# A change to a kernel

A Trainium2 kernel in Tile for eight cores. Each change is traced through the code before it is run; then its result is given, and at the end why.

## The inputs

From the reference program:

~~~python
D_MODEL = 1024
BATCH = 1
SEQ = 2048
DEPTH = 1
SB_HEADS = 8
SB_HEAD_DIM = 64
SB_WIDTH = SB_HEADS * SB_HEAD_DIM
SB_BLOCK = 128
DN_HEADS = 4
DN_HEAD_DIM = 128
DN_WIDTH = DN_HEADS * DN_HEAD_DIM
DN_CHUNK = 64
CONV_WIDTH = 4
MIX_WIDTH = SB_WIDTH + DN_WIDTH
IN_WIDTH = 3 * SB_WIDTH + 4 * DN_WIDTH + 2 * DN_HEADS
D_FF = 4 * D_MODEL
N_MOD = 6
EPS = 1e-6
kernel_name = "stickbreak_gdn_hybrid_adaln"
_drawn_inputs = setup_float32
def setup_float32(seed: int = 0) -> dict:
    key = jax.random.key(0)
    ks = jax.random.split(key, 20)
    f32 = jnp.float32
    x = jax.random.normal(ks[0], (BATCH, SEQ, D_MODEL), f32)
    c = jax.random.normal(ks[1], (BATCH, D_MODEL), f32)
    w_ada = jax.random.normal(ks[2], (DEPTH, D_MODEL, N_MOD * D_MODEL), f32) * (0.5 * D_MODEL ** -0.5)
    b_ada = jax.random.normal(ks[3], (DEPTH, N_MOD * D_MODEL), f32) * 0.01
    norm_mix = 1.0 + 0.02 * jax.random.normal(ks[4], (DEPTH, D_MODEL), f32)
    norm_mlp = 1.0 + 0.02 * jax.random.normal(ks[5], (DEPTH, D_MODEL), f32)
    w_in = jax.random.normal(ks[6], (DEPTH, D_MODEL, IN_WIDTH), f32) * D_MODEL ** -0.5
    sb_q_norm = 1.0 + 0.02 * jax.random.normal(ks[7], (DEPTH, SB_HEAD_DIM), f32)
    sb_k_norm = 1.0 + 0.02 * jax.random.normal(ks[8], (DEPTH, SB_HEAD_DIM), f32)
    conv_w = jax.random.normal(ks[9], (DEPTH, CONV_WIDTH, 3 * DN_WIDTH), f32) * CONV_WIDTH ** -0.5
    a_log = jnp.log(jax.random.uniform(ks[10], (DEPTH, DN_HEADS), f32, 1.0, 16.0))
    dt = jnp.exp(jax.random.uniform(ks[11], (DEPTH, DN_HEADS), f32, np.log(1e-3), np.log(1e-1)))
    dt_bias = dt + jnp.log(-jnp.expm1(-dt))
    dn_out_norm = 1.0 + 0.02 * jax.random.normal(ks[12], (DEPTH, DN_HEAD_DIM), f32)
    w_out = jax.random.normal(ks[13], (DEPTH, MIX_WIDTH, D_MODEL), f32) * MIX_WIDTH ** -0.5
    w_ff1 = jax.random.normal(ks[14], (DEPTH, D_MODEL, D_FF), f32) * D_MODEL ** -0.5
    w_ff2 = jax.random.normal(ks[15], (DEPTH, D_FF, D_MODEL), f32) * D_FF ** -0.5
    return {"x": x, "c": c, "w_ada": w_ada, "b_ada": b_ada, "norm_mix": norm_mix,
            "norm_mlp": norm_mlp, "w_in": w_in, "sb_q_norm": sb_q_norm, "sb_k_norm": sb_k_norm,
            "conv_w": conv_w, "a_log": a_log, "dt_bias": dt_bias, "dn_out_norm": dn_out_norm,
            "w_out": w_out, "w_ff1": w_ff1, "w_ff2": w_ff2}
def setup_float32(seed=0):
    import zlib
    import numpy as np
    out = dict(_drawn_inputs(seed))
    spreads = {}
    factors = {'b_ada': 3.541,
     'norm_mix': 8.0,
     'norm_mlp': 6.284,
     'sb_q_norm': 8.0,
     'sb_k_norm': 8.0,
     'a_log': 3.101,
     'dn_out_norm': 8.0}
    for name, (base, spread) in spreads.items():
        noise = np.random.default_rng([zlib.crc32(name.encode()), seed]).standard_normal(out[name].shape)
        drawn = base * np.exp(spread * noise) if base else spread * noise
        out[name] = __import__('jax').numpy.asarray(drawn.astype(out[name].dtype))
    for name, factor in factors.items():
        out[name] = (out[name] * factor).astype(out[name].dtype)
    return out
def setup_inputs():
    return {k: jnp.asarray(v).astype(jnp.bfloat16) for k, v in setup_float32(0).items()}
~~~

## The kernel

This version passes the check below. Parts that the changes do not touch are left out, as marked.

~~~python
from contextlib import ExitStack
import numpy as np
import ml_dtypes
import concourse.bass as bass
from concourse import mybir
BF = mybir.dt.bfloat16
F32 = mybir.dt.float32
AF = mybir.ActivationFunctionType
OP = mybir.AluOpType
ALL = [list(range(8))]
P = 128
EPS = 1e-6
DBG = None
def input_shard_spec():
    ax = ("core_a", "core_b", "hbm")
    return {"x": (None, ax, None)}
def _consts():
    i = np.arange(P)
    r, c = i[:, None], i[None, :]
    bf = {
        "ident": (r == c),
        "blk64": (r // 64 == c // 64),
# ... lines 23 to 37 left out
def kernel(tc, ins, outs):
    nc = tc.nc
    V, S, G, T_ = nc.vector, nc.scalar, nc.gpsimd, nc.tensor
    pid = nc.partition_id()
# ... lines 42 to 44 left out
    out = outs[0]
    def dbg(name, ap):
        if DBG is not None:
            DBG(nc, name, ap)
# ... lines 49 to 57 left out
    pc = es.enter_context(tc.tile_pool(name="pc", bufs=1))
    psum = es.enter_context(tc.tile_pool(name="psum", bufs=4, space=bass.MemoryType.PSUM))
    def mm(shape, dt=F32):
        return psum.tile(shape, dt, tag="mm", name="mm", bufs=4)
    nacc = [0]
    def acc(shape, dt=F32, s=None):
        if s is None:
            s = nacc[0] % 2
            nacc[0] += 1
        return psum.tile(shape, dt, tag="acc%d" % s, name="acc", bufs=2)
    SY = nc.sync
    xs = pc.tile([P, 2, 1024], BF, name="xs")
    cT = pc.tile([P, 8], BF, name="cT")
    cb = pc.tile([P, len(bn), P], BF, name="cb")
    cf = pc.tile([P, len(fn), P], F32, name="cf")
    pt = pc.tile([P, 4], F32, name="pt")
    bT = pc.tile([P, 6], BF, name="bT")
    nmT = pc.tile([P, 16], BF, name="nmT")
    gq = pc.tile([P, 1], BF, name="gq")
    cw = pc.tile([P, 3, 4], BF, name="cw")
    al = pc.tile([P, 2], BF, name="al")
    gon = pc.tile([P, 1], BF, name="gon")
    mid = ExitStack()
    gd = mid.enter_context(tc.tile_pool(name="gd", bufs=1))
    wk = mid.enter_context(tc.tile_pool(name="wk", bufs=3))
    gb = mid.enter_context(tc.tile_pool(name="gb", bufs=1))
    dr = es.enter_context(tc.tile_pool(name="dr", bufs=1, space=bass.MemoryType.DRAM))
    late = ExitStack()
    ph = late.enter_context(tc.tile_pool(name="ph", bufs=1, side="right"))
    early = ExitStack()
    p0 = early.enter_context(tc.tile_pool(name="p0", bufs=1, side="right"))
    wae = p0.tile([P, 8, 256], BF, name="wae")
    W0 = ph.tile([P, 8, 322], BF, name="W0")
    W1 = ph.tile([P, 8, 384], BF, name="W1")
    onesr = pc.tile([1, 512], BF, name="onesr")
    nc.vector.memset(onesr[:], 1.0)
    ab8 = ph.tile([P, 8, 8], BF, name="ab8")
    B = {k: cb[:, i, :] for i, k in enumerate(bn)}
    FC = {k: cf[:, i, :] for i, k in enumerate(fn)}
    par0, par1 = pt[:, 0:1], pt[:, 1:2]
    wi = ins["w_in"][0, :, :].rearrange("(k p) c -> p k c", p=P)
    wa_v = ins["w_ada"][0, :, :].rearrange("(k p) c -> p k c", p=P)
    def wseg(w, d, s, n):
        SY.dma_start(out=w[:, :, d:d + n], in_=wi[:, :, bass.ds(s, n)], allow_slow_non_contiguous=True)
    SY.dma_start(out=cT[:], in_=ins["c"][0, :].rearrange("(k p) -> p k", p=P), allow_slow_non_contiguous=True)
    SY.dma_start(out=xs[:, 0, :], in_=ins["x"][0, 0:P, :])
    SY.dma_start(out=wae[:], in_=wa_v[:, :, bass.ds(pid * 256, 256)])
    SY.dma_start(out=xs[:, 1, :], in_=ins["x"][0, P:2 * P, :])
    S.preload_act_table_set("natural_log_exp_and_others")
    SY.dma_start(out=cb[:, 0:2, :], in_=cb_d[:, 0:2 * P].rearrange("p (n c) -> p n c", c=P))
    SY.dma_start(out=bT[:, 0:2], in_=ins["b_ada"][0, bass.ds(pid * 256, 256)].rearrange("(k p) -> p k", p=P), allow_slow_non_contiguous=True)
    SY.dma_start(out=nmT[:, 0:8], in_=ins["norm_mix"][0, :].rearrange("(k p) -> p k", p=P), allow_slow_non_contiguous=True)
    wseg(W0, 128, 1024 + pid * 64, 64)
    SY.dma_start(out=ab8[:], in_=wi[:, :, 3584:3592], allow_slow_non_contiguous=True)
    SY.dma_start(out=pt[:], in_=pt_d[bass.ds(pid, 1), :, :].rearrange("a p c -> (a p) c"))
    SY.dma_start(out=gq[0:64, :], in_=ins["sb_q_norm"][0, :].rearrange("(p o) -> p o", o=1))
    SY.dma_start(out=gq[64:128, :], in_=ins["sb_k_norm"][0, :].rearrange("(p o) -> p o", o=1))
# ... lines 115 to 117 left out
    def loads_b():
        for g in (1, 0, 2):
            SY.dma_start(out=cw[:, g, :], in_=ins["conv_w"][0, :, bass.ds(g * 512 + hd * 128, 128)].rearrange("t p -> p t"), allow_slow_non_contiguous=True)
        SY.dma_start(out=al[:, 0:1], in_=ins["a_log"][0:1, bass.ds(hd, 1)].to_broadcast([P, 1]))
        SY.dma_start(out=al[:, 1:2], in_=ins["dt_bias"][0:1, bass.ds(hd, 1)].to_broadcast([P, 1]))
        SY.dma_start(out=cf[:], in_=cf_d[:, :].rearrange("p (n c) -> p n c", c=P))
        SY.dma_start(out=cb[:, 2:, :], in_=cb_d[:, 2 * P:].rearrange("p (n c) -> p n c", c=P))
        for i, g in enumerate((0, 2, 3)):
            wseg(W1, 128 * i, 1536 + 512 * g + hd * 128, 128)
        SY.dma_start(out=gon[:], in_=ins["dn_out_norm"][0, :].rearrange("(p o) -> p o", o=1))
        SY.dma_start(out=bT[:, 2:6], in_=ins["b_ada"][0, bass.ds(2048 + pid * 512, 512)].rearrange("(k p) -> p k", p=P), allow_slow_non_contiguous=True)
        SY.dma_start(out=nmT[:, 8:16], in_=ins["norm_mlp"][0, :].rearrange("(k p) -> p k", p=P), allow_slow_non_contiguous=True)
    epsb = pc.tile([P, 1], F32, name="epsb")
    V.memset(epsb[:], EPS)
    one1 = pc.tile([P, 1], F32, name="one1")
    V.memset(one1[:], 1.0)
    def sigm(o, i):
        V.tensor_scalar(o, i, -1.0, 80.0, OP.mult, OP.min)
        S.activation(o, o, AF.Exp)
        V.tensor_scalar(o, o, 1.0, None, OP.add)
        V.reciprocal(o, o)
    es.enter_context(tc.manual_schedule(engines={mybir.EngineType.Activation}))
    start_order = es.enter_context(ExitStack())
    start_order.enter_context(tc.manual_schedule(engines={mybir.EngineType.Activation, mybir.EngineType.Pool}))
    cs32 = pc.tile([P, 8], F32, name="cs32")
    scv = pc.tile([P, 8], BF, name="scv")
    sigm(cs32[:], cT[:])
    V.tensor_tensor(scv[:], cs32[:], cT[:], OP.mult)
    ss = pc.tile([P, 2], F32, name="ss")
    rx = pc.tile([P, 2], F32, name="rx")
    xn = p0.tile([P, 2, 1024], BF, name="xn")
    for t in range(2):
        S.activation(xn[:, t, :], xs[:, t, :], AF.Square, accum_out=ss[:, t:t + 1])
        S.activation(rx[:, t:t + 1], ss[:, t:t + 1], AF.Ln, bias=epsb[:], scale=1.0 / 1024)
        S.activation(rx[:, t:t + 1], rx[:, t:t + 1], AF.Exp, scale=-0.5)
    def modvec(w, n, b0, nm, pool=None):
        mps = (pool or mm)([P, n])
        for i in range(n):
            for k in range(8):
                T_.matmul(mps[:, i:i + 1], w[:, k, i * P:(i + 1) * P], scv[:, k:k + 1], start=k == 0, stop=k == 7)
        ml_ = pc.tile([P, n], F32, name=nm + "l")
        V.tensor_tensor(ml_[:], mps[:], bT[:, b0:b0 + n], OP.add)
        return ml_, pc.tile([P, 8, n], F32, name=nm)
    mEl, mET = modvec(wae, 2, 0, "mE")
    xTs = []
    for t in range(2):
        V.tensor_scalar(xn[:, t, :], xs[:, t, :], rx[:, t:t + 1], None, OP.mult)
        tp = mm([P, 8, P], BF)
        for k in range(8):
            T_.transpose(tp[:, k, :], xn[:, t, k * P:(k + 1) * P], B["ident"])
        xT = p0.tile([P, 8, P], BF, name="xT%d" % t)
        V.tensor_copy(xT[:, 0:4, :], tp[:, 0:4, :])
        S.activation(xT[:, 4:8, :], tp[:, 4:8, :], AF.Copy)
        xTs.append(xT)
    hT = [ph.tile([P, 8, 8, P], BF, name="hT%d" % t) for t in range(2)]
    with tc.collective(replica_groups=ALL, shared_outs=[mET[:], hT[0][:], hT[1][:]], sems=3, stream="x0") as cc:
        for i, (dst, src) in enumerate(((mET, mEl), (hT[0], xTs[0]), (hT[1], xTs[1]))):
            d = dst[:] if i == 0 else dst[:].rearrange("p r k t -> p r (k t)")
            f = src[:] if i == 0 else src[:].rearrange("p k t -> p (k t)")
            inc = cc.remote_dma_broadcast_einops(d, f, remote_sem=cc.sems[i], repeat="R p f -> S p R f")
            cc.wait_inc(cc.sems[i], inc, acquire=[dst[:]])
    V.tensor_copy(cb[:, 2, 0:1], hT[0][:, 0, 0, 0:1])
    V.tensor_copy(cf[:, 0, 0:1], hT[0][:, 0, 0, 0:1])
    V.tensor_copy(W1[:, 0, 0:1], hT[0][:, 0, 0, 0:1])
    for g in range(3):
        V.tensor_copy(cw[:, g, 0:1], xTs[1][:, 0, 0:1])
    V.tensor_copy(al[:, 0:1], xTs[1][:, 0, 0:1])
    loads_b()
    mE = mET[:].rearrange("p a b -> p (a b)")
    am = pc.tile([P, 16], F32, name="am")
    V.tensor_copy(W0[:, :, 192:193], ab8[:, :, bass.ds(hd, 1)])
    V.tensor_copy(W0[:, :, 193:194], ab8[:, :, bass.ds(hd + 4, 1)])
    start_pe = es.enter_context(ExitStack())
    start_pe.enter_context(tc.manual_schedule(engines={mybir.EngineType.Activation, mybir.EngineType.Pool, mybir.EngineType.PE}))
    dum = acc([P, 512])
    for i in range(16):
        T_.matmul(dum[:], xTs[1][:, i % 8, :], xTs[1][:, 0:4, :], start=True, stop=True)
    shb = pc.tile([P, 8], BF, name="shb")
    V.tensor_copy(shb[:], mE[:, 0:8])
    V.scalar_tensor_tensor(am[:, 0:8], mE[:, 8:16], 1.0, nmT[:, 0:8], OP.add, OP.mult)
    bps = mm([P, 260])
    for k in range(8):
        T_.matmul(bps[0:1, 0:194], shb[:, k:k + 1], W0[:, k, 0:194], start=k == 0, stop=k == 7)
    for k in range(8):
        T_.matmul(bps[:, 256:257], W0[:, k, 194:322], shb[:, k:k + 1], start=k == 0, stop=k == 7)
    brow_ = pc.tile([1, 194], BF, name="brow_")
    V.tensor_copy(brow_[:], bps[0:1, 0:194])
    bcol = pc.tile([P, 4], F32, name="bcol")
    V.tensor_copy(bcol[:, 1:2], bps[:, 256:257])
    for k in range(8):
        if k % 3 == 2:
            S.activation(W0[:, k, :], W0[:, k, :], AF.Copy, scale=am[:, k:k + 1])
        else:
            V.tensor_scalar(W0[:, k, :], W0[:, k, :], am[:, k:k + 1], None, OP.mult)
    def wg(g, k):
        if g == 1:
            return W0[:, k, 194:322]
        i = {0: 0, 2: 1, 3: 2}[g]
        return W1[:, k, 128 * i:128 * i + 128]
# ... lines 217 to 219 left out
            off[q, kb] = o_
            o_ += min(512, 512 * (q + 1) - 128 * kb)
    gqs = pc.tile([P, 1], F32, name="gqs")
    qk = gd.tile([P, 2048], BF, name="qk")
    kz = gd.tile([P, 2048], BF, name="kz", tag="kz")
    G.memset(kz[64:128, :], 0.0)
    qk4 = qk[:].rearrange("p (r t c) -> p r t c", t=2, c=P)
    kz4 = kz[:].rearrange("p (r t c) -> p r t c", t=2, c=P)
    vp = gd.tile([P, 16, P], BF, name="vp")
    ab = gd.tile([P, 16, 2], F32, name="ab")
    diag = gd.tile([P, 3, 4, P], BF, name="diag", tag="diag")
    for g in (1, 0, 2):
        for t in range(4):
            G.tensor_scalar(diag[:, g, t, :], B["ident"], cw[:, g, t:t + 1], None, OP.mult)
    raw = gd.tile([P, 4, 1040], BF, name="raw", tag="raw")
    gz = gd.tile([P, 1024], BF, name="gz")
    sil = gd.tile([P, 3, 1024], BF, name="sil", tag="sil")
    gz4 = gz[:].rearrange("p (s t c) -> p s t c", t=2, c=P)
    def gdn_proj(t, gs):
        for g in gs:
            ps = acc([P, 4, P])
            for k in range(8):
                T_.matmul(ps[:], wg(g, k), hT[t][:, bass.ds(par * 4, 4), k, :],
                          start=k == 0, stop=k == 7)
            if g < 3:
                dst = raw[:, g, 8:1032].rearrange("p (s t c) -> p s t c", t=2, c=P)[:, :, t, :]
            else:
                dst = gz4[:, :, t, :]
            if g != 2:
                V.tensor_scalar(dst, ps[:], bcol[:, g:g + 1], None, OP.add)
            else:
                S.activation(dst, ps[:], AF.Identity, bias=bcol[:, g:g + 1])
    def a_proj(t, g):
        ps = acc([P, 4, P])
        T_.matmul(ps[:], brow_[0:1, 0:P], onesr[0:1, :], start=True, stop=False)
        for k in range(8):
            T_.matmul(ps[:], W0[:, k, 0:P], hT[t][:, 4 * g:4 * g + 4, k, :], start=False, stop=k == 7)
        return ps
    def a_sq(ps):
        sq = wk.tile([P, 512], BF, name="sq", bufs=2)
        S.activation(sq[:], ps[:].rearrange("p a b -> p (a b)"), AF.Square)
        return sq
    def a_fin(ps, sq, t, g):
        s2 = mm([P, 512])
        T_.matmul(s2[:], B["blk64"], sq[:], start=True, stop=True)
        rs = wk.tile([P, 512], F32, name="rs", bufs=2)
        S.activation(rs[:], s2[:], AF.Ln, bias=epsb[:], scale=1.0 / 64)
        S.activation(rs[:], rs[:], AF.Exp, scale=-0.5)
        V.scalar_tensor_tensor(qk4[:, 4 * g:4 * g + 4, t, :], ps[:], gqs[:], rs[:].rearrange("p (a b) -> p a b", a=4), OP.mult, OP.mult)
        nc.sync.dma_start(out=kz4[0:64, 4 * g:4 * g + 4, t, :], in_=qk4[64:128, 4 * g:4 * g + 4, t, :])
    def v_proj(t, g):
        pv = mm([P, 4, 66])
        for j in range(4):
            T_.matmul(pv[:, j, :], onesr[0:1, 0:P], brow_[0:1, 128:194], start=True, stop=False)
            for k in range(8):
                T_.matmul(pv[:, j, :], hT[t][:, 4 * g + j, k, :], W0[:, k, 128:194], start=False, stop=k == 7)
        sl = slice(8 * g + t, 8 * g + t + 7, 2)
        V.tensor_scalar(vp[:, sl, 0:64], pv[:, :, 0:64], par0, None, OP.mult)
        V.tensor_scalar(vp[:, sl, 64:128], pv[:, :, 0:64], par1, None, OP.mult)
        V.tensor_copy(ab[:, sl, :], pv[:, :, 64:66])
    sp = gd.tile([P, 17408], BF, name="sp")
    ztiles = ([(kb, q) for kb in range(15, 3, -1) for q in (3, 2) if kb - 4 * (3 - q) >= 0 for kb in (kb - 4 * (3 - q),)]
              + [(kb, 3) for kb in range(3, -1, -1)] + [(kb, 1) for kb in range(7, -1, -1)] + [(kb, 0) for kb in range(3, -1, -1)])
    def softplus(n):
        for _ in range(n):
            if not ztiles:
                return
            kb, q = ztiles.pop(0)
            c0 = max(128 * kb, 512 * q)
            n = 512 * (q + 1) - c0
            ps = acc([P, 512])
            T_.matmul(ps[:, 0:n], kz[:, 128 * kb:128 * kb + P], qk[:, c0:c0 + n], start=True, stop=True)
            o = off[q, kb]
            S.activation(sp[:, o:o + n], ps[:, 0:n], AF.Softplus)
            if c0 == 128 * kb:
                G.tensor_tensor(sp[:, o:o + P], sp[:, o:o + P], B["strict"], OP.mult)
    def halo(g, pool):
        ps = pool([P, 4])
        for k in range(8):
            T_.matmul(ps[:, 0:3], wg(g, k), hT[1][:, 3, k, 125:128], start=k == 0, stop=k == 7)
        V.tensor_scalar(raw[:, g, 5:8], ps[:, 0:3], bcol[:, g:g + 1], par1, OP.add, OP.mult)
    def conv(g, pool):
        for tt in range(2):
            ps = pool([P, 512])
            for t in range(4):
                T_.matmul(ps[:], diag[:, g, t, :], raw[:, g, 5 + t + 512 * tt:517 + t + 512 * tt], start=t == 0, stop=t == 3)
            S.activation(sil[:, g, 512 * tt:512 * tt + 512], ps[:], AF.Silu)
    lnd = pc.tile([P, 1], F32, name="lnd")
    V.memset(lnd[:], float(-0.5 * np.log(128.0)))
    qn = gb.tile([P, 2, 1024], BF, name="qn")
    def l2(g, pool):
        for tt in range(2):
            cs = slice(512 * tt, 512 * tt + 512)
            sq = wk.tile([P, 512], BF, name="sq", bufs=2)
            V.tensor_tensor(sq[:], sil[:, g, cs], sil[:, g, cs], OP.mult)
            s2 = pool([P, 512])
            T_.matmul(s2[:], B["ones"], sq[:], start=True, stop=True)
            rs = wk.tile([P, 512], F32, name="rs", bufs=2)
            S.activation(rs[:], s2[:], AF.Ln, bias=epsb[:])
            rb = wk.tile([P, 512], BF, name="rb", bufs=2)
            if g == 0:
                S.activation(rb[:], rs[:], AF.Exp, scale=-0.5, bias=lnd[:])
            else:
                S.activation(rb[:], rs[:], AF.Exp, scale=-0.5)
            V.tensor_tensor(qn[:, g, cs], sil[:, g, cs], rb[:], OP.mult)
    NLE = "natural_log_exp_and_others"
    early.close()
    V.tensor_scalar(gqs[0:64, :], gq[0:64, :], 0.125, None, OP.mult)
    V.tensor_copy(gqs[64:128, :], gq[64:128, :])
    gdn_proj(0, (1,))
# ... lines 330 to 335 left out
    gdn_proj(1, (1,))
    halo(1, mm)
    for g in range(2):
        a_fin(pa0[g], sqs[g], 0, g)
    shb2 = pc.tile([P, 8], BF, name="shb2")
    V.tensor_copy(shb2[:], raw[:, 1, 8:16])
    V.tensor_copy(shb2[:], shb[:])
    bps1 = acc([P, 4])
    for g in (0, 2, 3):
        for k in range(8):
# ... lines 346 to 356 left out
    abo = gb.tile([P, 8, 2], F32, name="abo")
    V.tensor_scalar(abo[:], ab[:, 0:8, :], par0, None, OP.mult)
    V.scalar_tensor_tensor(abo[:], ab[:, 8:16, :], par1, abo[:], OP.mult, OP.add)
    alf = gb.tile([P, 2], F32, name="alf")
    S.activation(alf[:], al[:], AF.Copy)
    nea = gb.tile([P, 1], F32, name="nea")
    S.activation(nea[:], alf[:, 0:1], AF.Exp)
    gt = gb.tile([P, 8], F32, name="gt")
    ya = gb.tile([P, 8], F32, name="ya")
    yb = gb.tile([P, 8], F32, name="yb")
# ... lines 367 to 372 left out
    bet = gb.tile([P, 8], F32, name="bet")
# ... lines 374 to 382 left out
    e3 = gb.tile([P, 3, 8], F32, name="e3")
    gcol = gb.tile([P, 8], F32, name="gcol")
# ... lines 385 to 390 left out
    beg = gb.tile([P, 8], F32, name="beg")
    V.tensor_tensor(beg[:], bet[:], eg, OP.mult)
    nbet = gb.tile([P, 8], F32, name="nbet")
    V.tensor_scalar(nbet[:], bet[:], -1.0, None, OP.mult)
    ug = gb.tile([P, 8, P], F32, name="ug", tag="ug")
    idb = gb.tile([P, 8, P], BF, name="idb", tag="idb")
    V.tensor_tensor(ug[:], FC["tri"].unsqueeze(1).to_broadcast([P, 8, P]), gt[:].unsqueeze(2).to_broadcast([P, 8, P]), OP.mult)
    V.tensor_tensor(idb[:], B["ident"].unsqueeze(1).to_broadcast([P, 8, P]), nbet[:].unsqueeze(2).to_broadcast([P, 8, P]), OP.mult)
    dec = gb.tile([P, 8, P], BF, name="dec")
    decb = gb.tile([P, 8, P], BF, name="decb", tag="decb")
    egr = gb.tile([P, 1024], BF, name="egr", tag="egr")
# ... lines 402 to 409 left out
    difa = gb.tile([P, 8, P], F32, name="difa", tag="ug")
# ... lines 411 to 415 left out
    def decay_k():
        for h in range(2):
            hs = slice(4 * h, 4 * h + 4)
            S.activation(dec[:, hs, :], difs[h], AF.Exp)
            brow = mm([P, 4, P])
            for j in range(4):
                T_.matmul(brow[:, j, :], B["ones"], idb[:, 4 * h + j, :], start=True, stop=True)
            V.tensor_tensor(decb[:, hs, :], brow[:], dec[:, hs, :], OP.mult)
            G.tensor_tensor(dec[:, hs, :], dec[:, hs, :], B["incl"].unsqueeze(1).to_broadcast([P, 4, P]), OP.mult)
    def decay_q():
        for h in range(2):
            S.activation(egr[:, 512 * h:512 * h + 512], rpss[h][:].rearrange("p a b -> p (a b)"), AF.Exp)
    a_fin(pa1[1], sqs[1], 1, 1)
    decay_k()
    gdn_proj(1, (2,))
    start_pe.close()
    start_order.close()
    decay_q()
    dbg("qk", qk[:])
    qe = gb.tile([P, 1024], BF, name="qe")
    MT = gb.tile([P, 8, P], BF, name="MT", tag="MT")
    IT = gb.tile([P, 8, P], BF, name="IT")
    for h in range(2):
        hs = slice(4 * h, 4 * h + 4)
        kps = mm([P, 4, P])
        for j in range(4):
            cs = slice((4 * h + j) * P, (4 * h + j + 1) * P)
            T_.matmul(kps[:, j, :], qn[:, 1, cs], qn[:, 1, cs], start=True, stop=True)
        V.tensor_tensor(MT[:, hs, :], kps[:], decb[:, hs, :], OP.mult)
    kbe = gb.tile([P, 8, P], BF, name="kbe", tag="kbe")
    kdc = gb.tile([P, 8, P], BF, name="kdc")
    vb = gb.tile([P, 8, P], BF, name="vb")
    X = gb.tile([P, 8, P], BF, name="X", tag="X")
    Y = gb.tile([P, 8, P], BF, name="Y")
    idB = B["ident"].unsqueeze(1).to_broadcast([P, 4, P])
    for l in range(7):
        sz = 1 << l
        if l:
            levT = B["levT%d" % l].rearrange("p (b w s) -> p b w s", w=2, s=sz)[:, :, 0, :].unsqueeze(1).to_broadcast([P, 4, 64 // sz, sz])
        def cols(a, w):
            return a.rearrange("p n (b w s) -> p n b w s", w=2, s=sz)[:, :, :, w, :]
        def cmp(a):
            return a.rearrange("p n (b s) -> p n b s", s=sz)
        for h in range(2):
# ... lines 460 to 469 left out
            Pm = wk.tile([P, 4, P], BF, name="Pm")
# ... lines 471 to 483 left out
            if l < 6:
                V.tensor_tensor(Xe, Xe, cmp(xp[:]), OP.add)
            V.tensor_tensor(Yo, Yo, cmp(yp[:]), OP.add)
    nwT = gb.tile([P, 8, P], BF, name="nwT", tag="idb")
    for h in range(2):
        hs = slice(4 * h, 4 * h + 4)
        tp = mm([P, 4, P], BF)
        for j in range(4):
            T_.transpose(tp[:, j, :], qn[:, 1, (4 * h + j) * P:(4 * h + j + 1) * P], B["ident"])
        def col(v):
            return v[:, hs].unsqueeze(2).to_broadcast([P, 4, P])
        V.tensor_tensor(kbe[:, hs, :], tp[:], col(beg), OP.mult)
        V.tensor_tensor(kdc[:, hs, :], tp[:], col(ekd), OP.mult)
    for h in range(2):
        wp = mm([P, 4, P])
        for j in range(4):
            T_.matmul(wp[:, j, :], kbe[:, 4 * h + j, :], Y[:, 4 * h + j, :], start=True, stop=True)
        V.tensor_scalar(nwT[:, 4 * h:4 * h + 4, :], wp[:], -1.0, None, OP.mult)
    for g in (0, 3):
        softplus(7)
        gdn_proj(0, (g,))
        if g < 3:
            halo(g, acc)
        softplus(7)
        gdn_proj(1, (g,))
    softplus(100)
    conv(2, acc)
    conv(0, acc)
    S.activation(gz[:], gz[:], AF.Silu)
    V.tensor_scalar(gz[:], gz[:], gon[:], None, OP.mult)
    dbg("sil", sil[:])
    S.preload_act_table_set(NLE)
    l2(0, acc)
    dbg("qn", qn[:])
    for h in range(2):
        hs = slice(4 * h, 4 * h + 4)
        ips = acc([P, 4, P])
        for j in range(4):
            cs = slice((4 * h + j) * P, (4 * h + j + 1) * P)
            T_.matmul(ips[:, j, :], qn[:, 1, cs], qn[:, 0, cs], start=True, stop=True)
        V.tensor_tensor(IT[:, hs, :], ips[:], dec[:, hs, :], OP.mult)
        G.tensor_tensor(qe[:, 512 * h:512 * h + 512], qn[:, 0, 512 * h:512 * h + 512], egr[:, 512 * h:512 * h + 512], OP.mult)
    late.close()
    pwe = es.enter_context(tc.tile_pool(name="pwe", bufs=1, side="right"))
    wal = gb.tile([P, 8, 512], BF, name="wal", tag="snd")
    SY.dma_start(out=wal[:], in_=wa_v[:, :, bass.ds(2048 + pid * 512, 512)])
    w1v = ins["w_ff1"][0, :, :].rearrange("(k p) c -> p k c", p=P)
    w2v = ins["w_ff2"][0, :, :].rearrange("(k p) c -> p k c", p=P)
    mLl, mLT = modvec(wal, 4, 2, "mL", acc)
    with tc.collective(replica_groups=ALL, shared_outs=[mLT[:]], sems=1, stream="m") as cc:
        inc = cc.remote_dma_broadcast_einops(mLT[:], mLl[:], remote_sem=cc.sems[0], repeat="R p f -> S p R f")
        cc.wait_inc(cc.sems[0], inc, acquire=[mLT[:]])
    mL = mLT[:].rearrange("p a b -> p (a b)")
    V.scalar_tensor_tensor(am[:, 8:16], mL[:, 16:24], 1.0, nmT[:, 8:16], OP.add, OP.mult)
    gbc = pwe.tile([P, 2, 1024], F32, name="gbc")
    grow = dr.tile([2, 1024], F32, name="grow")
    for i, base in enumerate((0, 24)):
        SY.dma_start(out=grow[i, :].rearrange("(k p) -> p k", p=P), in_=mL[:, base:base + 8], allow_slow_non_contiguous=True)
    for i in range(2):
        SY.dma_start(out=gbc[:, i, :], in_=grow[i:i + 1, :].to_broadcast([P, 1024]))
    wo = pwe.tile([P, 8, 1024], BF, name="wo")
    SY.dma_start(out=wo[:], in_=ins["w_out"][0, :, :].rearrange("(k p) c -> p k c", p=P))
    NE = 3
    w1 = [pwe.tile([P, 8, 512], BF, name="w1_%d" % i) for i in range(NE)]
    for i in range(NE):
        SY.dma_start(out=w1[i][:], in_=w1v[:, :, 512 * i:512 * i + 512])
    for h in range(2):
        hs = slice(4 * h, 4 * h + 4)
        tp = mm([P, 4, P], BF)
        for j in range(4):
            T_.transpose(tp[:, j, :], sil[:, 2, (4 * h + j) * P:(4 * h + j + 1) * P], B["ident"])
        V.tensor_tensor(vb[:, hs, :], tp[:], bet[:, hs].unsqueeze(2).to_broadcast([P, 4, P]), OP.mult)
    Sf = [gb.tile([P, 2, P], F32, name="Sf%d" % i) for i in range(2)]
    Sb = gd.tile([P, 9, 2, P], BF, name="Sb", tag="raw")
    vn = gd.tile([P, 8, P], BF, name="vn", tag="diag")
    Sall = gb.tile([P, 8, P], F32, name="Sall", tag="ug")
    V.memset(Sf[0][:, 0, :], 0.0)
    V.tensor_copy(Sf[0][:, 1, :], B["ident"])
    V.tensor_copy(Sb[:, 0, :, :], Sf[0][:])
    for n in range(8):
# ... lines 564 to 567 left out
        vt = wk.tile([P, 2, P], BF, name="vt", bufs=2)
# ... lines 569 to 573 left out
    with tc.collective(replica_groups=ALL, shared_outs=[Sall[:]], sems=1, stream="m") as cc:
        inc = cc.remote_dma_broadcast_einops(Sall[:], Sf[0][:, 0, :], remote_sem=cc.sems[0], repeat="R p f -> S p R f")
        cc.wait_inc(cc.sems[0], inc, acquire=[Sall[:]])
    phT = gb.tile([P, 8, P], BF, name="phT", tag="kbe")
    tp = mm([P, 8, P], BF)
# ... lines 579 to 581 left out
    def scan_fix():
        Si = gb.tile([P, P], BF, name="Si")
        V.tensor_scalar(Si[:], Sall[:, bass.ds(hd * 2, 1), :].rearrange("p a c -> p (a c)"), par1, None, OP.mult)
        for h in range(2):
            hs = slice(4 * h, 4 * h + 4)
            fp = mm([P, 4, P])
            for j in range(4):
                T_.matmul(fp[:, j, :], phT[:, 4 * h + j, :], Si[:], start=True, stop=True)
            V.tensor_tensor(Sb[:, hs, 0, :], fp[:], Sb[:, hs, 0, :], OP.add)
        for h in range(2):
            hs = slice(4 * h, 4 * h + 4)
            up = mm([P, 4, P])
            for j in range(4):
                n = 4 * h + j
                T_.matmul(up[:, j, :], Y[:, n, :], vb[:, n, :], start=True, stop=False)
                T_.matmul(up[:, j, :], nwT[:, n, :], Sb[:, n, 0, :], start=False, stop=True)
            V.tensor_copy(vn[:, hs, :], up[:])
    snd = gb.tile([P, 2, 8, 256], BF, name="snd", tag="snd")
    gst = {}
    def gdn_a(h):
        op = mm([P, 4, P])
        for j in range(4):
            n = 4 * h + j
            T_.matmul(op[:, j, :], Sb[:, n, 0, :], qe[:, n * P:(n + 1) * P], start=True, stop=False)
            T_.matmul(op[:, j, :], vn[:, n, :], IT[:, n, :], start=False, stop=True)
        sq = wk.tile([P, 512], BF, name="sq", bufs=2)
        S.activation(sq[:], op[:].rearrange("p a b -> p (a b)"), AF.Square)
        gst[h] = op, sq
    def gdn_b(h):
        op, sq = gst[h]
        s2 = mm([P, 512])
        T_.matmul(s2[:], B["ones"], sq[:], start=True, stop=True)
        rs = wk.tile([P, 512], F32, name="rs", bufs=2)
        S.activation(rs[:], s2[:], AF.Ln, bias=epsb[:], scale=1.0 / 128)
        S.activation(rs[:], rs[:], AF.Exp, scale=-0.5)
        gst[h] = op, rs
    def gdn_c(h):
        op, rs = gst[h]
        V.tensor_tensor(rs[:], rs[:], gz[:, 512 * h:512 * h + 512], OP.mult)
        for d in range(2):
            V.tensor_tensor(snd[:, 1, 4 * d + 2 * h:4 * d + 2 * h + 2, :],
                            op[:].rearrange("p (a b) c -> p a (b c)", a=2),
                            rs[:].rearrange("p (a b) -> p a b", a=2), OP.mult)
    mrg = pc.tile([P, 8, 256], BF, name="mrg")
    x1p = {}
    def a2a(w):
        rcv = gd.tile([P, 8, 256], BF, name="rcv%d" % w, tag=("kz", "raw")[w])
        with tc.collective(replica_groups=ALL, shared_outs=[rcv[:]], sems=1, stream=("x0", "x1")[w]) as cc:
            inc = cc.remote_dma_broadcast_einops(rcv[:], snd[:, w], remote_sem=cc.sems[0], rearrange="R p S f -> S p R f")
            cc.wait_inc(cc.sems[0], inc, acquire=[rcv[:]])
        rv = rcv[:].rearrange("p (a two) f -> p a two f", two=2)
        if w:
            V.tensor_copy(mrg[:, 4:8, :], rv[:, :, bass.ds(hf, 1), :].rearrange("p a o f -> p a (o f)"))
        else:
            V.tensor_copy(mrg[0:64, 0:4, :], rv[0:64, :, 0, :])
            V.tensor_copy(mrg[64:128, 0:4, :], rv[64:128, :, 1, :])
    def warm(l, r, n):
        ps = acc([P, 512])
        for _ in range(n):
            T_.matmul(ps[:], l, r, start=True, stop=True)
    def wout(t, hh, w):
        cs = slice(512 * hh, 512 * hh + 512)
        if w:
            x1p[t, hh] = mm([P, 512])
            T_.matmul(x1p[t, hh][:], B["ident"], xs[:, t, cs], start=True, stop=False)
        for k in range(4):
            T_.matmul(x1p[t, hh][:], mrg[:, 4 * w + k, t * P:(t + 1) * P], wo[:, 4 * w + k, cs], start=False, stop=w == 0 and k == 3)
    order = {0: [(3, kb) for kb in range(15, -1, -1)] + [(0, kb) for kb in range(3, -1, -1)],
             1: [(2, kb) for kb in range(11, -1, -1)] + [(1, kb) for kb in range(7, -1, -1)]}
    def width(q, kb):
        return min(512, 512 * (q + 1) - 128 * kb)
    beta = {}
    e2s = [gb.tile([P, 1024], F32, name="e2a"), gd.tile([P, 1024], F32, name="e2b", tag="sil")]
    bts = [[gb.tile([P, 1024], BF, name="bt0"), gb.tile([P, 1024], BF, name="bt1", tag="MT")],
           [gb.tile([P, 1024], BF, name="bt2", tag="X"), gb.tile([P, 1024], BF, name="bt3", tag="decb")]]
    def beta_pair(s, i):
        if i >= 10:
            return
        (q, ka), (_, kb) = order[s][2 * i], order[s][2 * i + 1]
        na, nb = width(q, ka), width(q, kb)
        o = off[q, ka]
        e2 = e2s[s]
        S.activation(e2[:, 0:na + nb], sp[:, o:o + na + nb], AF.Exp, scale=-1.0)
        bt = bts[s][i % 2]
        G.tensor_scalar(bt[:, 0:na + nb], e2[:, 0:na + nb], -1.0, 1.0, OP.mult, OP.add)
        beta[q, ka], beta[q, kb] = bt[:, 0:na], bt[:, na:na + nb]
    bank = {}
    for s in range(2):
        beta_pair(s, 0)
    for step in range(20):
        if step == 3:
            S.activation(gbc[:, 0, 0:1], gbc[:, 0, 0:1], AF.Copy)
        if 4 <= step < 12:
            k = step - 4
            S.activation(wo[:, k, 0:1], wo[:, k, 0:1], AF.Copy)
            for c in (0, 512):
                V.tensor_tensor(wo[:, k, c:c + 512], wo[:, k, c:c + 512], gbc[:, 0, c:c + 512], OP.mult)
        if step == 12:
            scan_fix()
        if step in (14, 15):
            gdn_a(step - 14)
        if step in (15, 16):
            gdn_b(step - 15)
        if step in (16, 17):
            gdn_c(step - 16)
        if step == 17:
            a2a(1)
        for s in range(2):
            q, kb = order[s][step]
            first, last = kb == 4 * q + 3, kb == 0
            if first:
                bank[q] = (acc([P, 512], s=s), acc([P, 512], s=s))
            Sp, Op = bank[q]
            n = width(q, kb)
# ... lines 696 to 698 left out
            E = wk.tile([P, 512], BF, name="E", bufs=4)
            S.activation(E[:, 0:n], Sp[:, c0:512], AF.Exp)
            if not last:
                T_.matmul(Sp[:, c0:512], B["nrem"], sp[:, o:o + n], start=False, stop=False, skip_group_check=True)
            V.tensor_tensor(E[:, 0:n], E[:, 0:n], beta.pop((q, kb)), OP.mult)
            T_.matmul(Op[:, c0:512], vp[:, kb, :], E[:, 0:n], start=first, stop=last, skip_group_check=True)
            if last:
                V.tensor_copy(snd[:, 0, 2 * q:2 * q + 2, :], Op[:].rearrange("p (a b) -> p a b", a=2))
        beta_pair(step % 2, step // 2 + 1)
    for t in range(2):
        for hh in range(2):
            wout(t, hh, 1)
    a2a(0)
    warm(snd[:, 0, 0, 0:P], snd[:, 0, 0:2, :], 16)
    for t in range(2):
        for hh in range(2):
            wout(t, hh, 0)
    mid.close()
    pf = es.enter_context(tc.tile_pool(name="pf", bufs=1))
    pw = es.enter_context(tc.tile_pool(name="pw", bufs=1, side="right"))
    w1 += [pw.tile([P, 8, 512], BF, name="w1_%d" % i) for i in range(NE, 8)]
    w2 = [pw.tile([P, 4, 1024], BF, name="w2_%d" % i) for i in range(8 - NE)] + [pwe.tile([P, 4, 1024], BF, name="w2_%d" % (8 - NE + i), tag="w1_%d" % i) for i in range(NE)]
# ... lines 721 to 724 left out
    x1 = pf.tile([P, 2, 1024], F32, name="x1")
    h2T = pf.tile([P, 8, 256], BF, name="h2T", tag="h2T")
    s1 = pf.tile([P, 2, 4], F32, name="s1")
    for t in range(2):
        xb = pf.tile([P, 1024], BF, name="xb", bufs=2)
        jk = pf.tile([P, 1024], BF, name="jk")
        for hh in range(2):
            cs = slice(512 * hh, 512 * hh + 512)
            S.activation(jk[:, cs], x1p[t, hh][:], AF.Square, accum_out=s1[:, t, hh:hh + 1])
            V.tensor_copy(xb[:, cs], x1p[t, hh][:])
        V.tensor_tensor(s1[:, t, 2:3], s1[:, t, 0:1], s1[:, t, 1:2], OP.add)
        S.activation(s1[:, t, 2:3], s1[:, t, 2:3], AF.Ln, bias=epsb[:], scale=1.0 / 1024)
        S.activation(s1[:, t, 3:4], s1[:, t, 2:3], AF.Exp, scale=-0.5)
        dg = pf.tile([P, P], BF, name="dg", bufs=2)
        V.tensor_scalar(dg[:], B["ident"], s1[:, t, 3:4], None, OP.mult)
        for hh in range(2):
            tp = acc([P, 4, P])
            for k in range(4):
                T_.matmul(tp[:, k, :], xb[:, (4 * hh + k) * P:(4 * hh + k + 1) * P], dg[:], start=True, stop=True)
            for k in range(4):
                kk = 4 * hh + k
                if k == 3:
                    S.activation(h2T[:, kk, t * P:(t + 1) * P], tp[:, k, :], AF.Identity, bias=mL[:, 8 + kk:9 + kk], scale=am[:, 8 + kk:9 + kk])
                else:
                    V.tensor_scalar(h2T[:, kk, t * P:(t + 1) * P], tp[:, k, :], am[:, 8 + kk:9 + kk], mL[:, 8 + kk:9 + kk], OP.mult, OP.add)
        if t == 0:
            warm(xb[:, 0:P], xb[:, 0:512], 0)
    for t in range(2):
        for hh in range(2):
            S.activation(x1[:, t, 512 * hh:512 * hh + 512], x1p[t, hh][:], AF.Copy)
    dbg("x1", x1[:])
    h1 = pf.tile([P, 32, 256], BF, name="h1")
    for f in range(0, 32, 2):
        ps = acc([P, 2, 256])
        for j in range(2):
            for k in range(8):
                T_.matmul(ps[:, j, :], w1[(f + j) // 4][:, k, ((f + j) % 4) * P:((f + j) % 4 + 1) * P], h2T[:, k, :], start=k == 0, stop=k == 7)
        S.activation(h1[:, f:f + 2, :], ps[:], AF.Relu)
        V.tensor_tensor(h1[:, f:f + 2, :], h1[:, f:f + 2, :], h1[:, f:f + 2, :], OP.mult)
    y = pf.tile([P, 2, 1024], BF, name="y")
    for n_, (t, c, n) in enumerate(((0, 0, 512), (0, 512, 512), (1, 0, 512), (1, 512, 256), (1, 768, 256))):
        cs = slice(c, c + n)
        ps = mm([P, 512])
        for f in range(32):
            T_.matmul(ps[:, 0:n], h1[:, f, t * P:(t + 1) * P], w2[f // 4][:, f % 4, cs], start=f == 0, stop=f == 31)
        yt = pf.tile([P, 512], F32, name="yt", bufs=2)
        V.tensor_tensor(yt[:, 0:n], ps[:, 0:n], gbc[:, 1, cs], OP.mult)
        V.tensor_tensor(y[:, t, cs], yt[:, 0:n], x1[:, t, cs], OP.add)
        ya_ = pf.tile([P, 8, n], BF, name="yall%d" % n_, tag="ya%d" % (n_ % 2) if n_ < 4 else "h2T")
        with tc.collective(replica_groups=ALL, shared_outs=[ya_[:]], sems=1, stream="x%d" % (n_ % 2)) as cc:
            inc = cc.remote_dma_broadcast_einops(ya_[:], y[:, t, cs], remote_sem=cc.sems[0], repeat="R p f -> S p R f")
            cc.wait_inc(cc.sems[0], inc, acquire=[ya_[:]])
        nc.sync.dma_start(out=out[0, :, :].rearrange("(r t p) c -> p r t c", t=2, p=P)[:, :, t, cs], in_=ya_[:])
    es.close()
~~~

## The check

Each version is built for the chip and then run in the instruction-level simulator with its race detector on. The run must end, and the outputs must be finite and agree with the reference within bounds. A version can fail by a data race, a semaphore race, a deadlock, NaN or inf, wrong values, a read of memory that it has not written, or a refusal by the build. The simulator fills memory that was never written with NaN and refuses most reads of bytes that still belong to an earlier tile. Tile gives a tile its slot at its first write; tiles of one tag take their slots in the order in which the code first writes them, while other ready work may be reordered; a deadlock over slots is found when the kernel is built.

## Change 1, to the kernel above

~~~diff
--- before.py
+++ after.py
@@ -84,9 +84,7 @@
     dr = es.enter_context(tc.tile_pool(name="dr", bufs=1, space=bass.MemoryType.DRAM))
     late = ExitStack()
     ph = late.enter_context(tc.tile_pool(name="ph", bufs=1, side="right"))
-    early = ExitStack()
-    p0 = early.enter_context(tc.tile_pool(name="p0", bufs=1, side="right"))
-    wae = p0.tile([P, 8, 256], BF, name="wae")
+    wae = gd.tile([P, 8, 256], BF, name="wae", tag="sil")
     W0 = ph.tile([P, 8, 322], BF, name="W0")
     W1 = ph.tile([P, 8, 384], BF, name="W1")
     onesr = pc.tile([1, 512], BF, name="onesr")
@@ -145,7 +143,7 @@
     V.tensor_tensor(scv[:], cs32[:], cT[:], OP.mult)
     ss = pc.tile([P, 2], F32, name="ss")
     rx = pc.tile([P, 2], F32, name="rx")
-    xn = p0.tile([P, 2, 1024], BF, name="xn")
+    xn = gb.tile([P, 2, 1024], BF, name="xn", tag="ug")
     for t in range(2):
         S.activation(xn[:, t, :], xs[:, t, :], AF.Square, accum_out=ss[:, t:t + 1])
         S.activation(rx[:, t:t + 1], ss[:, t:t + 1], AF.Ln, bias=epsb[:], scale=1.0 / 1024)
@@ -165,7 +163,7 @@
         tp = mm([P, 8, P], BF)
         for k in range(8):
             T_.transpose(tp[:, k, :], xn[:, t, k * P:(k + 1) * P], B["ident"])
-        xT = p0.tile([P, 8, P], BF, name="xT%d" % t)
+        xT = gb.tile([P, 8, P], BF, name="xT%d" % t, tag=("MT", "X")[t])
         V.tensor_copy(xT[:, 0:4, :], tp[:, 0:4, :])
         S.activation(xT[:, 4:8, :], tp[:, 4:8, :], AF.Copy)
         xTs.append(xT)
@@ -183,6 +181,8 @@
         V.tensor_copy(cw[:, g, 0:1], xTs[1][:, 0, 0:1])
     V.tensor_copy(al[:, 0:1], xTs[1][:, 0, 0:1])
     loads_b()
+    wal = gb.tile([P, 8, 512], BF, name="wal", tag="snd")
+    SY.dma_start(out=wal[:], in_=wa_v[:, :, bass.ds(2048 + pid * 512, 512)])
     mE = mET[:].rearrange("p a b -> p (a b)")
     am = pc.tile([P, 16], F32, name="am")
     V.tensor_copy(W0[:, :, 192:193], ab8[:, :, bass.ds(hd, 1)])
@@ -220,7 +220,7 @@
             off[q, kb] = o_
             o_ += min(512, 512 * (q + 1) - 128 * kb)
     gqs = pc.tile([P, 1], F32, name="gqs")
-    qk = gd.tile([P, 2048], BF, name="qk")
+    qk = gd.tile([P, 2048], BF, name="qk", tag="qk")
     kz = gd.tile([P, 2048], BF, name="kz", tag="kz")
     G.memset(kz[64:128, :], 0.0)
     qk4 = qk[:].rearrange("p (r t c) -> p r t c", t=2, c=P)
@@ -323,7 +323,6 @@
                 S.activation(rb[:], rs[:], AF.Exp, scale=-0.5)
             V.tensor_tensor(qn[:, g, cs], sil[:, g, cs], rb[:], OP.mult)
     NLE = "natural_log_exp_and_others"
-    early.close()
     V.tensor_scalar(gqs[0:64, :], gq[0:64, :], 0.125, None, OP.mult)
     V.tensor_copy(gqs[64:128, :], gq[64:128, :])
     gdn_proj(0, (1,))
@@ -428,7 +427,11 @@
     a_fin(pa1[1], sqs[1], 1, 1)
     decay_k()
     gdn_proj(1, (2,))
+    mLl, mLT = modvec(wal, 4, 2, "mL", acc)
     start_pe.close()
+    with tc.collective(replica_groups=ALL, shared_outs=[mLT[:]], sems=1, stream="m") as cc:
+        inc = cc.remote_dma_broadcast_einops(mLT[:], mLl[:], remote_sem=cc.sems[0], repeat="R p f -> S p R f")
+        cc.wait_inc(cc.sems[0], inc, acquire=[mLT[:]])
     start_order.close()
     decay_q()
     dbg("qk", qk[:])
@@ -499,7 +502,25 @@
         for j in range(4):
             T_.matmul(wp[:, j, :], kbe[:, 4 * h + j, :], Y[:, 4 * h + j, :], start=True, stop=True)
         V.tensor_scalar(nwT[:, 4 * h:4 * h + 4, :], wp[:], -1.0, None, OP.mult)
+    mrow = pc.tile([P, 4, 1024], BF, name="mrow")
+    def modrows():
+        mLs = pc.tile([P, 32], F32, name="mLs")
+        mLb = pc.tile([P, 32], BF, name="mLb")
+        mTs = pc.tile([32, P], BF, name="mTs")
+        S.activation(mLs[:], mLT[:].rearrange("p a b -> p (a b)"), AF.Copy)
+        V.tensor_copy(mLb[:, 0:8], mLs[:, 0:8])
+        V.tensor_copy(mLb[:, 8:16], mLs[:, 24:32])
+        V.scalar_tensor_tensor(mLb[:, 16:24], mLs[:, 16:24], 1.0, nmT[:, 8:16], OP.add, OP.mult)
+        V.tensor_copy(mLb[:, 24:32], mLs[:, 8:16])
+        mps = acc([32, P], BF)
+        T_.transpose(mps[:], mLb[:], B["ident"])
+        V.tensor_copy(mTs[:], mps[:])
+        grow = dr.tile([32, P], BF, name="grow")
+        SY.dma_start(out=grow[:], in_=mTs[:])
+        SY.dma_start(out=mrow[:].rearrange("p a b -> p (a b)"), in_=grow[:].rearrange("a b -> (a b)").unsqueeze(0).to_broadcast([P, 4096]))
     for g in (0, 3):
+        if g == 3:
+            modrows()
         softplus(7)
         gdn_proj(0, (g,))
         if g < 3:
@@ -513,34 +534,10 @@
     V.tensor_scalar(gz[:], gz[:], gon[:], None, OP.mult)
     dbg("sil", sil[:])
     S.preload_act_table_set(NLE)
-    l2(0, acc)
-    dbg("qn", qn[:])
-    for h in range(2):
-        hs = slice(4 * h, 4 * h + 4)
-        ips = acc([P, 4, P])
-        for j in range(4):
-            cs = slice((4 * h + j) * P, (4 * h + j + 1) * P)
-            T_.matmul(ips[:, j, :], qn[:, 1, cs], qn[:, 0, cs], start=True, stop=True)
-        V.tensor_tensor(IT[:, hs, :], ips[:], dec[:, hs, :], OP.mult)
-        G.tensor_tensor(qe[:, 512 * h:512 * h + 512], qn[:, 0, 512 * h:512 * h + 512], egr[:, 512 * h:512 * h + 512], OP.mult)
     late.close()
     pwe = es.enter_context(tc.tile_pool(name="pwe", bufs=1, side="right"))
-    wal = gb.tile([P, 8, 512], BF, name="wal", tag="snd")
-    SY.dma_start(out=wal[:], in_=wa_v[:, :, bass.ds(2048 + pid * 512, 512)])
     w1v = ins["w_ff1"][0, :, :].rearrange("(k p) c -> p k c", p=P)
     w2v = ins["w_ff2"][0, :, :].rearrange("(k p) c -> p k c", p=P)
-    mLl, mLT = modvec(wal, 4, 2, "mL", acc)
-    with tc.collective(replica_groups=ALL, shared_outs=[mLT[:]], sems=1, stream="m") as cc:
-        inc = cc.remote_dma_broadcast_einops(mLT[:], mLl[:], remote_sem=cc.sems[0], repeat="R p f -> S p R f")
-        cc.wait_inc(cc.sems[0], inc, acquire=[mLT[:]])
-    mL = mLT[:].rearrange("p a b -> p (a b)")
-    V.scalar_tensor_tensor(am[:, 8:16], mL[:, 16:24], 1.0, nmT[:, 8:16], OP.add, OP.mult)
-    gbc = pwe.tile([P, 2, 1024], F32, name="gbc")
-    grow = dr.tile([2, 1024], F32, name="grow")
-    for i, base in enumerate((0, 24)):
-        SY.dma_start(out=grow[i, :].rearrange("(k p) -> p k", p=P), in_=mL[:, base:base + 8], allow_slow_non_contiguous=True)
-    for i in range(2):
-        SY.dma_start(out=gbc[:, i, :], in_=grow[i:i + 1, :].to_broadcast([P, 1024]))
     wo = pwe.tile([P, 8, 1024], BF, name="wo")
     SY.dma_start(out=wo[:], in_=ins["w_out"][0, :, :].rearrange("(k p) c -> p k c", p=P))
     NE = 3
@@ -622,6 +619,16 @@
             V.tensor_tensor(snd[:, 1, 4 * d + 2 * h:4 * d + 2 * h + 2, :],
                             op[:].rearrange("p (a b) c -> p a (b c)", a=2),
                             rs[:].rearrange("p (a b) -> p a b", a=2), OP.mult)
+    def gdn_q():
+        l2(0, mm)
+        for h in range(2):
+            hs = slice(4 * h, 4 * h + 4)
+            ips = mm([P, 4, P])
+            for j in range(4):
+                cs = slice((4 * h + j) * P, (4 * h + j + 1) * P)
+                T_.matmul(ips[:, j, :], qn[:, 1, cs], qn[:, 0, cs], start=True, stop=True)
+            V.tensor_tensor(IT[:, hs, :], ips[:], dec[:, hs, :], OP.mult)
+            G.tensor_tensor(qe[:, 512 * h:512 * h + 512], qn[:, 0, 512 * h:512 * h + 512], egr[:, 512 * h:512 * h + 512], OP.mult)
     mrg = pc.tile([P, 8, 256], BF, name="mrg")
     x1p = {}
     def a2a(w):
@@ -651,7 +658,7 @@
     def width(q, kb):
         return min(512, 512 * (q + 1) - 128 * kb)
     beta = {}
-    e2s = [gb.tile([P, 1024], F32, name="e2a"), gd.tile([P, 1024], F32, name="e2b", tag="sil")]
+    e2s = [gb.tile([P, 1024], F32, name="e2a"), gd.tile([P, 1024], F32, name="e2b", tag="qk")]
     bts = [[gb.tile([P, 1024], BF, name="bt0"), gb.tile([P, 1024], BF, name="bt1", tag="MT")],
            [gb.tile([P, 1024], BF, name="bt2", tag="X"), gb.tile([P, 1024], BF, name="bt3", tag="decb")]]
     def beta_pair(s, i):
@@ -669,22 +676,21 @@
     for s in range(2):
         beta_pair(s, 0)
     for step in range(20):
-        if step == 3:
-            S.activation(gbc[:, 0, 0:1], gbc[:, 0, 0:1], AF.Copy)
-        if 4 <= step < 12:
-            k = step - 4
+        if 3 <= step < 11:
+            k = step - 3
             S.activation(wo[:, k, 0:1], wo[:, k, 0:1], AF.Copy)
             for c in (0, 512):
-                V.tensor_tensor(wo[:, k, c:c + 512], wo[:, k, c:c + 512], gbc[:, 0, c:c + 512], OP.mult)
+                V.tensor_tensor(wo[:, k, c:c + 512], wo[:, k, c:c + 512], mrow[:, 0, c:c + 512], OP.mult)
+        if step == 4:
+            gdn_q()
         if step == 12:
             scan_fix()
+        if step in (13, 14):
+            gdn_a(step - 13)
         if step in (14, 15):
-            gdn_a(step - 14)
-        if step in (15, 16):
-            gdn_b(step - 15)
-        if step in (16, 17):
-            gdn_c(step - 16)
-        if step == 17:
+            gdn_b(step - 14)
+            gdn_c(step - 14)
+        if step == 15:
             a2a(1)
         for s in range(2):
             q, kb = order[s][step]
@@ -709,7 +715,7 @@
         for hh in range(2):
             wout(t, hh, 1)
     a2a(0)
-    warm(snd[:, 0, 0, 0:P], snd[:, 0, 0:2, :], 16)
+    warm(snd[:, 0, 0, 0:P], snd[:, 0, 0:2, :], 8)
     for t in range(2):
         for hh in range(2):
             wout(t, hh, 0)
@@ -725,30 +731,37 @@
     x1 = pf.tile([P, 2, 1024], F32, name="x1")
     h2T = pf.tile([P, 8, 256], BF, name="h2T", tag="h2T")
     s1 = pf.tile([P, 2, 4], F32, name="s1")
-    for t in range(2):
-        xb = pf.tile([P, 1024], BF, name="xb", bufs=2)
-        jk = pf.tile([P, 1024], BF, name="jk")
+    xbs = [pf.tile([P, 1024], BF, name="xb%d" % t) for t in range(2)]
+    jk = pf.tile([P, 1024], BF, name="jk")
+    dgs = [pf.tile([P, P], BF, name="dg%d" % t) for t in range(2)]
+    def n2a(t):
         for hh in range(2):
             cs = slice(512 * hh, 512 * hh + 512)
             S.activation(jk[:, cs], x1p[t, hh][:], AF.Square, accum_out=s1[:, t, hh:hh + 1])
-            V.tensor_copy(xb[:, cs], x1p[t, hh][:])
+            V.tensor_tensor(xbs[t][:, cs], x1p[t, hh][:], mrow[:, 2, cs], OP.mult)
+    def n2b(t):
         V.tensor_tensor(s1[:, t, 2:3], s1[:, t, 0:1], s1[:, t, 1:2], OP.add)
         S.activation(s1[:, t, 2:3], s1[:, t, 2:3], AF.Ln, bias=epsb[:], scale=1.0 / 1024)
         S.activation(s1[:, t, 3:4], s1[:, t, 2:3], AF.Exp, scale=-0.5)
-        dg = pf.tile([P, P], BF, name="dg", bufs=2)
-        V.tensor_scalar(dg[:], B["ident"], s1[:, t, 3:4], None, OP.mult)
+        V.tensor_scalar(dgs[t][:], B["ident"], s1[:, t, 3:4], None, OP.mult)
+    def n2c(t):
         for hh in range(2):
             tp = acc([P, 4, P])
             for k in range(4):
-                T_.matmul(tp[:, k, :], xb[:, (4 * hh + k) * P:(4 * hh + k + 1) * P], dg[:], start=True, stop=True)
-            for k in range(4):
-                kk = 4 * hh + k
-                if k == 3:
-                    S.activation(h2T[:, kk, t * P:(t + 1) * P], tp[:, k, :], AF.Identity, bias=mL[:, 8 + kk:9 + kk], scale=am[:, 8 + kk:9 + kk])
-                else:
-                    V.tensor_scalar(h2T[:, kk, t * P:(t + 1) * P], tp[:, k, :], am[:, 8 + kk:9 + kk], mL[:, 8 + kk:9 + kk], OP.mult, OP.add)
-        if t == 0:
-            warm(xb[:, 0:P], xb[:, 0:512], 0)
+                c = (4 * hh + k) * P
+                T_.matmul(tp[:, k, :], mrow[0:1, 3, c:c + P], onesr[0:1, 0:P], start=True, stop=False)
+                T_.matmul(tp[:, k, :], xbs[t][:, c:c + P], dgs[t][:], start=False, stop=True)
+            o = h2T[:, 4 * hh:4 * hh + 4, t * P:(t + 1) * P]
+            if hh:
+                S.activation(o, tp[:], AF.Copy)
+            else:
+                V.tensor_copy(o, tp[:])
+    n2a(0)
+    n2b(0)
+    n2a(1)
+    n2b(1)
+    n2c(0)
+    n2c(1)
     for t in range(2):
         for hh in range(2):
             S.activation(x1[:, t, 512 * hh:512 * hh + 512], x1p[t, hh][:], AF.Copy)
@@ -768,7 +781,7 @@
         for f in range(32):
             T_.matmul(ps[:, 0:n], h1[:, f, t * P:(t + 1) * P], w2[f // 4][:, f % 4, cs], start=f == 0, stop=f == 31)
         yt = pf.tile([P, 512], F32, name="yt", bufs=2)
-        V.tensor_tensor(yt[:, 0:n], ps[:, 0:n], gbc[:, 1, cs], OP.mult)
+        V.tensor_tensor(yt[:, 0:n], ps[:, 0:n], mrow[:, 1, cs], OP.mult)
         V.tensor_tensor(y[:, t, cs], yt[:, 0:n], x1[:, t, cs], OP.add)
         ya_ = pf.tile([P, 8, n], BF, name="yall%d" % n_, tag="ya%d" % (n_ % 2) if n_ < 4 else "h2T")
         with tc.collective(replica_groups=ALL, shared_outs=[ya_[:]], sems=1, stream="x%d" % (n_ % 2)) as cc:
~~~

### Trace

1. The diff, in order.
 - `p0` goes; `wae` (4096 B) joins `gd` tag `sil`; `xn` (4096 B) joins `gb` tag `ug`; `xT0`/`xT1` (2048 B each) join tags `MT`/`X`.
 - `wal` (tag `snd`) and its DMA move to just after `loads_b()`. `qk` gains tag `qk`. `early.close()` goes.
 - `modvec(wal, ...)` and the `mLT` collective move to after `gdn_proj(1, (2,))`.
 - `mrow` [P,4,1024] BF, `modrows()` and `grow` [32,P] replace `gbc`, the old `grow`, `mL` and `am[:, 8:16]`.
 - `l2(0)`, `IT` and `qe` move into `gdn_q()`, called at step 4 with `mm` banks. `e2b` moves from tag `sil` to `qk`.
 - The `wo` scaling starts at step 3; `gdn_a/b/c` and `a2a(1)` come earlier; `warm` falls to 8.
 - The second norm is split into `n2a/n2b/n2c`, with the shift added by a K=1 matmul. `y` uses `mrow[:, 1]`.

2. Tag `sil`: `wae`, then `sil` (6144 B). `wae` is read only by `modvec(wae, 2, 0, "mE")`, before any `conv`, so `sil` can take the slot. `sil[:, 0]` is now read at step 4 by `l2(0, mm)`. Would the old `e2b` occupant have been a problem? Yes, since `beta_pair(1, 0)` writes it before the loop; `tag="qk"` on `e2b` removes that.

3. Tag `qk`: `qk` is 4096 B and `e2b` is 1024 × 4 = 4096 B. The last printed readers of `qk` are the `softplus` matmuls, all emitted by `softplus(100)`. Lines 696 to 698 in the loop are left out. The printed part forms beta as `1 - exp(-sp)` and multiplies it by `exp(Sp)`, so the logits are not needed again. No printed line reads `qk` after `e2b`'s first write.

4. Tag `ug`: `xn`, `ug`, `difa`, `Sall`, 4096 B each. `xn` is last read by the transposes into `tp`. Tags `MT` (`xT0`, `MT`, `bt1`) and `X` (`xT1`, `X`, `bt2`) hold 2048 B each. `xT0` and `xT1` are also sources of the broadcast. Could `MT` be written while a remote send still reads `xT0`? The sender is an accessor of the tile, and the tile's release depends on all its accessors. The data chain is also long: `MT` needs `decb` and `qn[:, 1]`, which come from the received `hT`. Arrival at this core does not prove that this core's sends to its peers have finished reading, so the accessor release is what orders it. `xT1` is also read by the 16 `dum` matmuls, emitted earlier than `X`.

5. Tag `snd`: `wal` and `snd` are 8192 B each. `wal` is read by 4 × 8 matmuls in `modvec`; `snd` is first written by a later `gdn_c` or the first `last` step. The order is kept. `bT[:, 2:6]` is loaded in `loads_b()`, before the add into `mLl`.

6. Does the moved `modvec` or collective form a cycle? PE and Pool are in code order there. PE needs `wal` (DMA), `scv` and one `acc` slot. If left-out lines keep `rpss` in `acc`, those tiles are freed by `decay_q`, which needs only Activation after its earlier work and not Pool's wait. Pool waits for `mLl`, which needs only PE and Vector. Each core sends before its own `modrows()` stalls Activation on `mLT`, so no peer waits for something issued after its stall. Stream `m` still carries `mLT` before `Sall`.

7. `modrows()` layout: `mLT` column 4a+b holds ada columns 2048 + (4a+b)·128 + p. Columns 0–7 are the mixer gate, 8–15 the MLP shift, 16–23 the MLP scale, 24–31 the MLP gate. `mLb` reorders them to gate, MLP gate, (1+scale)·norm, shift. The transpose [128,32] → [32,128] makes row k element p land at k·128+p of `grow`, so `mrow` rows 0, 1, 2, 3 match those four in order. The uses are 0 for `wo`, 2 for `xbs`, 3 for the shift, 1 for `y`: all match. The transpose writes 128 bf16 values per row at unit step, an even run, the form the Trainium skill's PSUM page describes as landing in place. Vector copies `mps` out, then DMA goes SBUF → DRAM → SBUF with Tile tracking both tiles.

8. `mrow` is fully written (4 × 1024) by one DMA emitted before the loop; its first read is at step 3. Trips of the `wo` scaling: step 3 gives k=0, step 7 gives k=4, step 10 gives k=7. All eight slices are scaled, before `wout`.

9. `gdn_q()` at step 4: `sil[:, 0]`, `dec`, `egr` and `qn[:, 1]` are still live in the printed lines. `decb` is handed to `bt3`, but its last reader is the `MT` product. `IT` and `qe` are written at step 4 and read at step 13. PSUM: each half of `l2` takes one `mm` slot briefly, each `ips` one more; four slots suffice.

10. Steps 13 to 15: `gdn_a(0)`; then `gdn_a(1)`, `gdn_b(0)`, `gdn_c(0)`; then `gdn_b(1)`, `gdn_c(1)`, `a2a(1)`. At most two `op` and one `s2` hold `mm`. `scan_fix()` at 12 precedes them. Both halves of `snd[:, 1]` are written before `a2a(1)` sends it. `rcv1` takes tag `raw` from `Sb`, last read by `gdn_a(1)` at step 14, so this also closes.

11. `n2c`: for each k, the K=1 matmul has `start=True` and the second `start=False, stop=True`. A start clears bits over the whole bank, as the PSUM page says, but each column group is finished before the next start, so no partial sum is lost; finished data stays. `tp` is 4·128·4 = 2048 B, one bank. Result: shift[f] + x1·scale·rstd, with `dgs[t]` on the token axis: correct. Does the K=1 write collide with the K=128 write? The TensorE page says matmuls start and complete in program order; the PSUM page's hazard concerns different row tiles of one tiling mode, and a one-row operand beside a full-height one is not that pair.

12. `n2a` has one PSUM input and one SBUF input, legal on Vector. `n2b` reads both `accum_out` columns first. `x1p` tiles hold the four `mm` slots until the `x1` copies; `n2c` uses `acc`, so nothing waits on a held bank. Dropping `warm(..., 0)` only shifts the `acc` parity.

13. Space: early, `p0`'s 12288 B leave, while `mrow` 8192 and `mLs`, `mLb`, `mTs` (128 + 64 + 256) arrive: a fall. Late, `gbc`'s 8192 B leave `pwe`, for a net growth of 448 B. The final phase is roughly `pc` 23 KiB, `pwe` 40, `pw` 80, `pf` 58.5, about 202 of 208 KiB; the constants are partly left out, so the exact figure cannot be formed.

14. Precision: gates and shift are now bf16, and the scale is applied before a bf16 rounding, errors of the size already present in `xb` and `h2T`. `late.close()` still follows the last `hT` and `W1` use, `gdn_proj(1, (3,))`.

15. No fault was found. The riskiest new access is `MT`/`X` overwriting the broadcast sources `xT0`/`xT1`; it is closed by the release depending on every accessor, the sends in `remote_dma_broadcast_einops(d, f, ...)` included. Next is `e2b` over `qk`, closed by `softplus(100)` standing before `beta_pair(1, 0)`. The version is expected to pass.

Verdict before the run: it passes the check (chance of passing: 77 in 100).

### Result

The version passed the check.

## Why change 1 passed

A near version deadlocked:

~~~text
concourse.bass_interp.DeadlockException: Deadlock detected!
Tile rcv1_1818 (needed by I-1820, InstRemoteDMABroadcastHostgenTriggerAnt from kernel.py::636) is waiting for a slot of tag 'raw' of pool 'gd' (bufs=1); all of that tag's slots are held by Sb_1369.
Tile e2b_1465 (needed by I-1472, InstActivation from kernel.py::671) is waiting for a slot of tag 'sil' of pool 'gd' (bufs=1); all of that tag's slots are held by sil_332.
Tile w2_5_1968 (needed by I-1981, InstDMACopy from kernel.py::730) is waiting for a slot of tag 'w1_0' of pool 'pwe' (bufs=1); all of that tag's slots are held by w1_0_1349.
[cut]
~~~

From that version to this one:

~~~diff
--- before.py
+++ after.py
@@ -221,5 +221,5 @@
             o_ += min(512, 512 * (q + 1) - 128 * kb)
     gqs = pc.tile([P, 1], F32, name="gqs")
-    qk = gd.tile([P, 2048], BF, name="qk")
+    qk = gd.tile([P, 2048], BF, name="qk", tag="qk")
     kz = gd.tile([P, 2048], BF, name="kz", tag="kz")
     G.memset(kz[64:128, :], 0.0)
@@ -659,5 +659,5 @@
         return min(512, 512 * (q + 1) - 128 * kb)
     beta = {}
-    e2s = [gb.tile([P, 1024], F32, name="e2a"), gd.tile([P, 1024], F32, name="e2b", tag="sil")]
+    e2s = [gb.tile([P, 1024], F32, name="e2a"), gd.tile([P, 1024], F32, name="e2b", tag="qk")]
     bts = [[gb.tile([P, 1024], BF, name="bt0"), gb.tile([P, 1024], BF, name="bt1", tag="MT")],
            [gb.tile([P, 1024], BF, name="bt2", tag="X"), gb.tile([P, 1024], BF, name="bt3", tag="decb")]]
~~~

The easiest break was the slot for `e2b`. Its first write is the `S.activation(e2[...], sp[...], AF.Exp, scale=-1.0)` of `beta_pair(1, 0)`, before the `step` loop. Activation is under `manual_schedule`, so it runs in code order.

Change 1 moves `l2(0, ...)` into `gdn_q()` at step 4, so `sil[:, 0]` is read after that write. In the near version `e2b` sat on tag `sil` with `bufs=1`. The write needs `sil` released. The last read, `V.tensor_tensor(qn[:, g, cs], sil[:, g, cs], rb[:], OP.mult)`, needs `rb` from Activation's `Ln` and `Exp`, which stand behind the stalled write. The message names this pair: `e2b_1465`, needed by I-1472, waits on `sil_332`. The `rcv1` and `w2_5` entries are likely consequences.

With `tag="qk"` the slot holds `qk`, whose last printed readers are the `softplus` matmuls, all emitted by `softplus(100)`, ahead of `beta_pair(1, 0)`. Both tiles are 4096 B.

The earlier kernel kept `e2b` on `sil` safely, because `l2(0, acc)` stood before `beta_pair(1, 0)`. The rule comes from the code and the message: a one-slot tag's new tile must not be first written, on an engine kept in order, ahead of work that the old tile's last reader needs from that engine.

The trace in hindsight. The forecast was right. Step 2 decided it: it saw that `e2b` on tag `sil` would meet the later read of `sil[:, 0]`, and named `tag="qk"` as what removes that. Step 2 did not trace the cycle through `rb` on Activation.



Step 3 rested on left-out lines, the ones between `n = width(q, kb)` and `E`; the pass shows that no reader there blocks `qk`'s release. Step 6 guessed where `rpss` lives, and step 13's total for the constants was an estimate; the run settles that neither stopped this build. For the chip nothing is settled by this pass.

To carry over. When reads of a tile are moved later in a kernel with an engine under `manual_schedule`, check every tile that shares its one-slot tag: its first write must not stand, on that engine, ahead of work the old tile's last reader needs.
